# A change to a kernel

A Trainium2 kernel in raw Bass. Each change is traced through the code before it is run; then its result is given, and at the end why.

## The inputs

From the reference program:

~~~python
D_MODEL = 1024
BATCH = 1
SEQ = 256
DEPTH = 2
N_MIXERS = 2
N_SSM_LAYERS = (DEPTH + 1) // 2
N_ATTN_LAYERS = DEPTH // 2
RMS_EPS = 1e-6
SSM_GROUP = 16
SSM_GROUPS = D_MODEL // SSM_GROUP
SSM_STATE = 64
STEP_MIN = 1e-3
STEP_MAX = 1e-1
ATTN_HEAD_DIM = 64
ATTN_HEADS = D_MODEL // ATTN_HEAD_DIM
DILATED_GROUPS = ((128, 1), (512, 4), (2048, 16))
N_DIL_GROUPS = len(DILATED_GROUPS)
QKV_COLS = N_DIL_GROUPS * 3 * ATTN_HEADS * ATTN_HEAD_DIM
ATTN_BLOCK = 128
ROPE_THETA = 10000.0
PEER_HEADS = 8
PEER_N_KEYS = 128
PEER_N_EXPERTS = PEER_N_KEYS * PEER_N_KEYS
PEER_KEY_DIM = 256
PEER_HALF = PEER_KEY_DIM // 2
PEER_TOPK = 16
PEER_CHUNK = 128
kernel_name = "hybrid_s5_dilated_attn_peer"
_drawn_inputs = setup_inputs
def setup_inputs(seed: int = 0) -> dict:
    key = jax.random.key(seed)
    ks = jax.random.split(key, 20)
    f32 = jnp.float32
    nrm = jax.random.normal
    nA, nB = N_SSM_LAYERS, N_ATTN_LAYERS
    G, P, H = SSM_GROUPS, SSM_STATE, SSM_GROUP
    x = nrm(ks[0], (BATCH, SEQ, D_MODEL), f32)
    norm_mix = 1.0 + 0.02 * nrm(ks[1], (DEPTH, D_MODEL), f32)
    norm_ffn = 1.0 + 0.02 * nrm(ks[2], (DEPTH, D_MODEL), f32)
    norm_final = 1.0 + 0.02 * nrm(ks[3], (D_MODEL,), f32)
    s5_lam_re = -0.5 + 0.01 * nrm(ks[4], (nA, G, P), f32)
    s5_lam_im = jnp.pi * jnp.arange(P, dtype=f32) + 0.01 * nrm(ks[5], (nA, G, P), f32)
    s5_log_step = jax.random.uniform(ks[6], (nA, G), f32,
                                     minval=math.log(STEP_MIN), maxval=math.log(STEP_MAX))
    s5_b_re = nrm(ks[7], (nA, G, P, H), f32) * (2 * H) ** -0.5
    s5_b_im = nrm(ks[8], (nA, G, P, H), f32) * (2 * H) ** -0.5
    s5_c_re = nrm(ks[9], (nA, G, H, P), f32) * (2 * P) ** -0.5
    s5_c_im = nrm(ks[10], (nA, G, H, P), f32) * (2 * P) ** -0.5
    s5_d = nrm(ks[11], (nA, D_MODEL), f32)
    s5_w_glu = nrm(ks[12], (nA, D_MODEL, 2 * D_MODEL), f32) * D_MODEL ** -0.5
    attn_w_qkv = nrm(ks[13], (nB, D_MODEL, QKV_COLS), f32) * D_MODEL ** -0.5
    attn_w_o = nrm(ks[14], (nB, ATTN_HEADS * ATTN_HEAD_DIM, D_MODEL), f32) * (
        ATTN_HEADS * ATTN_HEAD_DIM) ** -0.5
    peer_w_q = nrm(ks[15], (DEPTH, D_MODEL, PEER_HEADS * PEER_KEY_DIM), f32) * D_MODEL ** -0.5
    peer_sub_keys = nrm(ks[16], (DEPTH, PEER_HEADS, 2, PEER_N_KEYS, PEER_HALF), f32) * PEER_HALF ** -0.5
    peer_u = nrm(ks[17], (DEPTH, PEER_N_EXPERTS, D_MODEL), f32) * D_MODEL ** -0.5
    peer_v = nrm(ks[18], (DEPTH, PEER_N_EXPERTS, D_MODEL), f32) * PEER_HEADS ** -0.5
    return {"x": x, "norm_mix": norm_mix, "norm_ffn": norm_ffn, "norm_final": norm_final,
            "s5_lam_re": s5_lam_re, "s5_lam_im": s5_lam_im, "s5_log_step": s5_log_step,
            "s5_b_re": s5_b_re, "s5_b_im": s5_b_im, "s5_c_re": s5_c_re, "s5_c_im": s5_c_im,
            "s5_d": s5_d, "s5_w_glu": s5_w_glu, "attn_w_qkv": attn_w_qkv, "attn_w_o": attn_w_o,
            "peer_w_q": peer_w_q, "peer_sub_keys": peer_sub_keys, "peer_u": peer_u,
            "peer_v": peer_v}
def setup_inputs(seed=0):
    import zlib
    import numpy as np
    out = dict(_drawn_inputs(seed))
    spreads = {}
    factors = {}
    for name, (base, spread) in spreads.items():
        noise = np.random.default_rng([zlib.crc32(name.encode()), seed]).standard_normal(out[name].shape)
        drawn = base * np.exp(spread * noise) if base else spread * noise
        out[name] = __import__('jax').numpy.asarray(drawn.astype(out[name].dtype))
    for name, factor in factors.items():
        out[name] = (out[name] * factor).astype(out[name].dtype)
    return out
~~~

## The kernel

This version passes the check below. Parts that the changes do not touch are left out, as marked.

~~~python
from contextlib import ExitStack
import numpy as np
import concourse.bass as bass
from concourse import mybir
F32 = mybir.dt.float32
U32 = mybir.dt.uint32
ALU = mybir.AluOpType
ACT = mybir.ActivationFunctionType
AX = mybir.AxisListType
P = 128
D = 1024
SEQ = 256
NC = SEQ // P
KT = D // P
EPS = 1e-6
GROUPS, STATE, GH = 64, 64, 16
PAIRS = GROUPS // 2
PPT = PAIRS // KT
HEADS, DH = 16, 64
DILATED = ((128, 1), (512, 4), (2048, 16))
NG = len(DILATED)
PH, NKEYS, TOPK = 8, 128, 16
QUARTERS = 4
QH, QHP = PH // QUARTERS, 2 * PH // QUARTERS
QSTEPS = QH * TOPK
HP = 2 * PH
STEPS = PH * TOPK
RING = 8
PAIRS_G = STEPS // 2
QUAD = 4
TG = P // QUAD
QUADS = STEPS // QUAD
QPQ = QUADS // QUARTERS
BLOCK = 512
NH = HEADS // 2
NEG = -3.0e38
MASKED = -8.0e30
TWO_PI = 6.283185
HALF_PI = 1.5707963
ROUND = 12582912.0
# ... lines 41 to 43 left out
C_ID, C_RAMP, C_IOTA, C_COS, C_SIN, C_REP, C_ALL = 0, 128, 256, 272, 400, 528, 656
M_AT = (0, NG * P)
M_ALL = NG * P + NG * 2 * P
A_WORDS = 15872
def item(layer, c, i):
    if layer == 0:
        return i - WQ0 if c == 0 else WT0 + i
    return WT0 + ITEMS0 + ITEMS1 * c + i
def norm_event(layer, c, ffn):
    return 4 * layer + 2 * c + ffn
def build(nc, x, gains, lam, b_in, c_out, d_skip, w_glu, w_qkv, w_o, w_q, keys, experts, consts,
          masks, out):
    ctx = ExitStack()
    with ctx:
        def sb(name, shape, dt=F32):
            return ctx.enter_context(nc.sbuf_tensor(name, shape, dt))
        def sem(name):
            return ctx.enter_context(nc.semaphore(name))
        X = sb("X", [P, NC, D])
        H = sb("H", [P, D])
# ... lines 64 to 76 left out
        S = sb("S", [P, 2, 2, TG])
# ... lines 78 to 87 left out
        ps = ctx.enter_context(nc.psum_tensor("ps", [P, 8, 512], F32))
# ... lines 89 to 92 left out
        own = con[:, C_REP:C_REP + TG]
        def banks(a, b):
            return ps[:, a:b, :].rearrange("p b n -> p (b n)")
        def view(t, at, *shape):
            n = int(np.prod(shape))
            v = t[:, at:at + n]
            if len(shape) == 2:
                v = v.rearrange("p (a b) -> p a b", a=shape[0])
            if len(shape) == 3:
                v = v.rearrange("p (a b c) -> p a b c", a=shape[0], b=shape[1])
            return v
        def spread(ap, axis, shape):
            return ap.unsqueeze(axis).to_broadcast(shape)
        cosT = view(area, 0, PAIRS, P)
        sinT = view(area, 4096, PAIRS, P)
        WB = view(area, 8192, KT, 2, P)
        CW = view(area, 10240, PAIRS, 2, 32)
# ... lines 110 to 113 left out
        MG = [view(area, 12288 + 512 * i, PPT, P) for i in (4, 5)]
        ZR, ZI = [view(hflat, 512 * i, PPT, P) for i in range(2)]
# ... lines 116 to 141 left out
        MS = view(qs, 0, PPT, P)
# ... lines 143 to 146 left out
        QT = view(area, 9216, NG, 4, P)
        RA = view(area, 10752, BLOCK)
        RB = view(area, 11264, BLOCK)
        RR = [view(area, 11776 + BLOCK * i, BLOCK) for i in range(2)]
        SS = [view(area, 10752 + 768 * i, 768) for i in range(2)]
        PT = [view(area, 12288 + 768 * i, 768) for i in range(2)]
        mask = view(area, 13824, 2 * NG * P)
        O = view(area, 14592, D)
        ring = view(ringmem, 0, RING, 2 * D)
        Hodd = view(area, 6144, 2, D)
        def hrep(phase, j):
            return Hodd[:, j, :] if phase % 2 and j < 2 else Hrep[:, j, :]
# ... lines 159 to 215 left out
        score_copied = sem("score_copied")
        best_ready = sem("best_ready")
        gate_exp = sem("gate_exp")
        sel_ready = sem("sel_ready")
# ... lines 220 to 234 left out
        qk_copied = sem("qk_copied")
        s_done = sem("s_done")
        s_masked = sem("s_masked")
        nmx_ready = sem("nmx_ready")
        p_ready = sem("p_ready")
        p_turned = sem("p_turned")
# ... lines 241 to 249 left out
        class Gather:
            def __init__(self, slot):
                self.slot, self.done = slot, 0
            def at(self, phase, n):
                if phase is None:
                    return
                end = STEPS * phase + 2 * min(n, PAIRS_G)
                while self.done < end:
                    self.slot(self.done)
                    self.done += 1
        def event(ph, i, heads=(0, QH)):
            if ph == 0 and i == 0:
                return heads[1]
            return QUARTERS * ph + i + 2
        FIRST = [(0, 0, (h, h + 1)) for h in range(QH)]
        BANKS0 = (5, 6, 7, 4)
        PARTS0_AT = 4
        ON_POOL = {5: 1, 6: 1}
        ACT_TURNS = 3
        SPREAD_TO = (2, 3, 2, 3, 2, 3, 4, 2)
        SPREAD_BEHIND = (None, None, 0, 1, 2, 3, None, 4)
        TOPK_PARTS = 4
        S5_AT, S5_K = 14, 4
        ROTATE_AT = 16, 18, 22, 26, 30, 34, 38, 42
        GLU_AT, NORM1_AT, WQ_AT = 46, 51, 54
        QKV_AT = 3, 27
        PARTS_AT = (1, 3, 4, 5, 7, 8, 9, 10, 11, 13, 14, 15)
        HEADS_AT = 17
        HALF_AT = 21
        WO_AT = 49
        @block.sync
        def _(sp):
            sp.dma_start(small[:, 0:3, :], lam).then_inc(lam_in, 16)
            sp.dma_start(con[:, 0:C_IOTA], consts[:, 0:C_IOTA]).then_inc(ramp_in, 16)
            sp.dma_start(X[:, 0, :], x[0:P, :]).then_inc(x_in[0], 16)
            sp.dma_start(gain[:, :], gains[0:1, :].to_broadcast([P, D])).then_inc(gain_in, 16)
            sp.dma_start(WB.rearrange("p a b c -> p (a b c)"), b_in).then_inc(wb_in, 16)
            sp.dma_start(craw[:, :, :, :], c_out).then_inc(craw_in, 16)
            sp.dma_start(con[:, C_IOTA:C_ALL], consts[:, C_IOTA:C_ALL]).then_inc(con_in, 16)
            sp.dma_start(skip[:, :], d_skip).then_inc(skip_in, 16)
            sp.dma_start(X[:, 1, :], x[P:2 * P, :]).then_inc(x_in[1], 16)
            def weights(layer, c, first, last):
                for i in range(first, last):
                    n = item(layer, c, i)
                    if layer == 0:
                        src = w_glu[i] if i < WQ0 else w_q[0, i - WQ0]
                    elif i < WO:
                        src = w_qkv[i]
                    elif i < WQ1:
                        src = w_o[i - WO]
                    else:
# ... lines 301 to 306 left out
            def next_gain(e, n):
                sp.wait_ge(normed, e)
                sp.dma_start(gain[:, :], gains[n:n + 1, :].to_broadcast([P, D])).then_inc(gain_in, 16)
            def load_keys(phase, ready, count):
                sp.wait_ge(ready, count)
                sp.dma_start(keysT, keys[phase // NC]).then_inc(keys_in, 16)
# ... lines 313 to 327 left out
            for c in range(NC):
# ... lines 329 to 331 left out
                weights(1, c, 2, 8)
                sp.wait_ge(score_done, event(1 + c, QUARTERS - 1))
                n = NG * P * (c + 1)
                sp.dma_start(mask[:, 0:n], masks[:, M_AT[c]:M_AT[c] + n]).then_inc(mask_in, 16)
                weights(1, c, 8, WO + 1)
                load_keys(2 + c, o_turned, c + 1)
# ... lines 338 to 344 left out
        def _(pe):
            def slot(s):
# ... lines 347 to 351 left out
                pe.wait_ge(s_ready, u + 1)
                if n == 0 and phase:
                    pe.wait_ge(peer_done, phase)
                for half in range(2):
# ... lines 356 to 362 left out
            def spread_block(phase, u, bank, behind):
                j, half = divmod(u, 2)
                rows_j = slice(TG * j, TG * (j + 1))
                if behind is not None:
                    pe.wait_ge(hrep_ready, 2 * QUAD * phase + behind + 1)
                pe.matmul(ps[:, bank, :], rep[rows_j, :], H[rows_j, half * 512:(half + 1) * 512],
                          start=True, stop=True, skip_group_check=True).then_inc(h_spread, 1)
            def spread_first():
                pe.wait_ge(normed, norm_event(0, 0, 1) + 1)
                for u in range(2 * QUAD):
                    spread_block(0, u, u % 4, u - 4 if u >= 4 else None)
            def spread_next(phase, blocks):
                for u in blocks:
                    if SPREAD_TO[u] == 4:
                        pe.wait_ge(best_ready, event(phase, 0))
                    spread_block(phase, u, SPREAD_TO[u], SPREAD_BEHIND[u])
            def phase_end(phase):
                g.at(phase, PAIRS_G - 2)
                spread_next(phase + 1, (4, 5))
                g.at(phase, PAIRS_G - 1)
                spread_next(phase + 1, (6,))
                g.at(phase, PAIRS_G)
                spread_next(phase + 1, (7,))
            def turn(src, event):
                pe.wait_ge(normed, event + 1)
                for k in range(KT):
                    last = pe.transpose(ps[:, 2 + k // 4, (k % 4) * P:(k % 4 + 1) * P],
                                        src[:, k * P:(k + 1) * P], ident)
                last.then_inc(turned, 1)
            def turn_halves(src, event, use):
                for half in range(2):
                    if half == 0:
                        pe.wait_ge(h_half, use + 1)
                    else:
                        pe.wait_ge(normed, event + 1)
                    for k in range(4 * half, 4 * half + 4):
                        last = pe.transpose(ps[:, 2 + half, (k % 4) * P:(k % 4 + 1) * P],
                                            src[:, k * P:(k + 1) * P], ident)
                    if half == 0:
                        last.then_inc(half_turned, 1)
                last.then_inc(turned, 1)
            def project(n, bank, act):
                pe.wait_ge(w_in[n % 2], 16 * (n // 2 + 1))
                for k in range(KT):
                    last = pe.matmul(ps[:, bank, :], act[:, k, :], wt[:, n % 2, k, :], start=(k == 0),
                                     stop=(k == KT - 1))
                last.then_inc(w_used, 1)
            def project_turned(n, bank, second_half=None, parts=(0, 1, 2, 3), done=None, w=None):
                if w is None:
                    pe.wait_ge(w_in[n % 2], 16 * (n // 2 + 1))
                    w = wt[:, n % 2]
                for k in range(KT):
                    if k == KT // 2 and second_half is not None:
                        pe.wait_ge(hT_ready, second_half + 1)
                    for m in parts:
                        last = pe.matmul(ps[:, bank, m * P:(m + 1) * P], w[:, k, m * P:(m + 1) * P],
                                         hT[:, k, :], start=(k == 0 and m == parts[0]), stop=(k == KT - 1),
                                         skip_group_check=True)
                last.then_inc(done or w_used, 1)
            def peer_scores(gphase, layer, c, at_norm, at_wq):
                e, ph = norm_event(layer, c, 1), NC * layer + c
                g.at(gphase, at_norm + 2)
                turn(H, e)
                for i in range(QUARTERS + 1):
                    g.at(gphase, at_wq + i)
                    if i == 0:
                        pe.wait_ge(hT_ready, e + 1)
                    if i < 2:
                        spread_next(ph, (2 * i, 2 * i + 1))
                    if i < QUARTERS:
                        project_turned(item(layer, c, (WQ0, WQ1)[layer] + i), 4 + i)
                    if i == 1:
                        pe.wait_ge(keys_in, 16 * (ph + 1))
                    if i >= 1:
                        pe.wait_ge(q_copied, event(ph, i - 1))
                        for m in range(QHP):
                            hp = QHP * (i - 1) + m
                            last = pe.matmul(ps[:, 3 + i, m * P:(m + 1) * P], qT[:, (i - 1) % 2, m, :],
                                             keysT[:, hp, :], start=True, stop=True,
                                             skip_group_check=True)
                        last.then_inc(score_done, 1)
            def s5_bu(c, k):
                u = KT * c + k
                if k >= 1:
                    pe.wait_ge(bu_used, u)
                if k == KT // 2:
                    pe.wait_ge(hT_ready, norm_event(0, c, 0) + 1)
                for r in range(2):
                    for q in range(PPT):
                        quad = slice(32 * q, 32 * (q + 1))
                        last = pe.matmul(ps[:, 4 + q, r * P:(r + 1) * P], WB[quad, k, r, :],
                                         hT[quad, k, :], start=True, stop=True, skip_group_check=True)
                last.then_inc(bu_ready, 1)
            def open_y():
                pe.transpose(ps[:, 2, 0:P], ident, ident).then_inc(y_open, 1)
# ... lines 458 to 491 left out
            def glu_rest(k):
                return pe.matmul(ps[:, 4, 0:P], gT[:, k, :], wglu[1][:, k, 384:512], start=(k == 0),
                                 stop=(k == KT - 1), skip_group_check=True)
            def first_scores():
# ... lines 496 to 498 left out
                def score(count, bank, i, parts=(0, 1, 2, 3)):
                    pe.wait_ge(q_copied, count)
                    for m in parts:
                        last = pe.matmul(ps[:, bank, m * P:(m + 1) * P], qT[:, i % 2, m, :],
                                         keysT[:, QHP * i + m, :], start=True, stop=True,
                                         skip_group_check=True)
                    last.then_inc(score_done, 1)
# ... lines 506 to 511 left out
                score(2, BANKS0[0], 0, (2, 3))
                pe.wait_ge(best_ready, 1)
                for i in (2, 3):
                    pe.wait_ge(wq_in[i - 2], 16)
# ... lines 516 to 523 left out
            def layer0(gphase, c):
# ... lines 525 to 529 left out
                else:
                    turn(H, e)
                    g.at(gphase, S5_AT)
                    pe.wait_ge(hT_ready, e + 1)
                    pe.wait_ge(best_ready, event(0, QUARTERS - 1))
                s5_bu(c, 0)
                open_y()
                for k in range(KT):
# ... lines 538 to 540 left out
                    g.at(gphase, ROTATE_AT[k] + 2)
                    if c == 0 and k == KT - 1:
                        pe.wait_ge(bu_used, KT)
                        for n in range(k - 1):
                            glu_rest(n)
                    if c == 0 and k:
                        glu_first(k - 1)
                    if c == 0 and k == KT - 1:
                        glu_rest(k - 1)
                    s5_y(c, k)
                if c == 0:
                    glu_first(KT - 1)
                    first_scores()
                    return
                for i in range(4):
                    g.at(gphase, GLU_AT + i)
                    if i == 0:
                        pe.wait_ge(y_gelu, KT * (c + 1))
                    project(item(0, c, GLU + i), 4 + i, gT)
                peer_scores(gphase, 0, c, NORM1_AT, WQ_AT)
            def attn_turn(n):
                m = 2 * (n // 3) + n % 3
                pe.wait_ge(roped, m + 1)
                if m >= 2:
                    pe.wait_ge(qk_copied, m - 1)
                for j in range(4):
                    last = pe.transpose(ps[:, 4 + m % 2, j * P:(j + 1) * P],
                                        RR[m % 2][:, j * P:(j + 1) * P], ident)
                last.then_inc(qk_turned, 1)
            def attn_s(c, half, h):
                u = HEADS * c + NH * half + h
                rows = slice(DH * (h % 2), DH * (h % 2 + 1))
                if h >= 2 - c:
                    pe.wait_ge(s_masked, u - 1 + c)
                for gr in range(NG):
                    for kb in range(c + 1):
                        at = (1 - c) * 512 * (u % 2) + (gr * (c + 1) + kb) * P
                        kt = K0[rows, gr, 4 * half + h // 2, :] if kb == 0 else K1[rows, gr, h // 2, :]
                        last = pe.matmul(ps[:, 2 + at // 512, at % 512:at % 512 + P],
                                         QT[rows, gr, h // 2, :], kt, start=True, stop=True,
                                         skip_group_check=True)
                last.then_inc(s_done, 1)
            def attn_pt(c, half, h):
                u = HEADS * c + NH * half + h
                pe.wait_ge(p_ready, u + 1)
                if u:
                    pe.wait_ge(pT_copied, u)
                for j in range(NG * (c + 1)):
                    last = pe.transpose(ps[:, 5 + j // 4, (j % 4) * P:(j % 4 + 1) * P],
                                        SS[u % 2][:, j * P:(j + 1) * P], ident)
                last.then_inc(p_turned, 1)
            def attn_pv(c, half, h):
                u = HEADS * c + NH * half + h
                pe.wait_ge(pT_copied, u + 1)
                if h == 0 and u:
                    pe.wait_ge(o_scaled, 2 * c + half)
                n = NG * (c + 1)
                for j in range(n):
                    gr, kb = divmod(j, c + 1)
                    vv = (V0[:, gr, (NH * half + h) * DH:(NH * half + h + 1) * DH] if kb == 0 else
                          V1[:, gr, h * DH:(h + 1) * DH])
                    last = pe.matmul(ps[:, 7, h * DH:(h + 1) * DH], PT[u % 2][:, j * P:(j + 1) * P], vv,
                                     start=(j == 0), stop=(j == n - 1), skip_group_check=True)
                last.then_inc(pv_done, 1)
            def layer1(gphase, c):
# ... lines 606 to 609 left out
                for half in range(2):
                    base = QKV_AT[half]
                    for j in range(11):
                        g.at(gphase, base + j)
                        n = 9 * (2 * c + half) + j
                        if j < 9:
                            if j == 0 and half == 0:
                                pe.wait_ge(hT_ready, e + 1)
                            if j == 0 and half == 1:
                                pe.wait_ge(s_masked, HEADS * c + NH)
                            if j >= 2 and j % 3 == 1:
                                pe.wait_ge(acc_v, (n - 2) // 3 + 1)
                            elif j >= 2:
                                pe.wait_ge(acc_roped, 2 * ((n - 2) // 3) + (n - 2) % 3 + 1)
                            project(item(1, c, QKV + 9 * half + j), 2 + j % 2, hT)
                        if j == 2 and half == 0:
                            pe.wait_ge(best_ready, event(c + 1, 1))
                        if j >= 2 and (j - 2) % 3 < 2:
                            attn_turn(n - 2)
                    base = HEADS_AT + HALF_AT * half
                    for i in range(NH + 3):
                        g.at(gphase, base + i)
                        if i == 0:
                            pe.wait_ge(best_ready, event(c + 1, QUARTERS - 1))
                            pe.wait_ge(qk_copied, 6 * (2 * c + half + 1))
                            pe.wait_ge(acc_roped, 6 * (2 * c + half + 1))
                            pe.wait_ge(acc_v, 3 * (2 * c + half + 1))
                        if 2 <= i < NH + 2:
                            attn_pt(c, half, i - 2)
                        if i >= 3:
                            attn_pv(c, half, i - 3)
                        if i < NH:
                            attn_s(c, half, i)
                g.at(gphase, WO_AT)
                pe.wait_ge(o_scaled, 2 * (c + 1))
                for k in range(KT):
                    last = pe.transpose(ps[:, 2 + k // 4, (k % 4) * P:(k % 4 + 1) * P],
                                        O[:, k * P:(k + 1) * P], ident)
                last.then_inc(o_turned, 1)
                for i in range(2):
                    g.at(gphase, WO_AT + 1 + i)
                    if i == 0:
                        pe.wait_ge(oT_ready, c + 1)
                    project(item(1, c, WO + i), 4 + i, gT)
                peer_scores(gphase, 1, c, WO_AT + 3, WO_AT + 7)
            pe.wait_ge(ramp_in, 16)
            layer0(None, 0)
            layer0(0, 1)
            phase_end(0)
            layer1(1, 0)
            phase_end(1)
            layer1(2, 1)
            phase_end(2)
            g.at(3, PAIRS_G)
        @block.scalar
        def _(act):
            steps = [0]
            def link(ins):
                steps[0] += 1
                ins.then_inc(act_step, 1)
                act.wait_ge(act_step, steps[0])
            def slot(s):
# ... lines 672 to 676 left out
                if at % QSTEPS == 1:
                    act.wait_ge(idx_ready, event(phase, at // QSTEPS, (0, 1)))
                if phase == 0 and at == QSTEPS // QH + 1:
                    act.wait_ge(idx_ready, event(0, 0))
                if u >= 2:
                    act.wait_ge(v_pe, u - 1)
# ... lines 683 to 696 left out
            def copy_block(phase, u, bank):
                j, half = divmod(u, 2)
                act.wait_ge(h_spread, 2 * QUAD * phase + u + 1)
                act.copy(hrep(phase, j)[:, half * 512:(half + 1) * 512], ps[:, bank, :]).then_inc(hrep_ready, 1)
            def spread_h():
                for u in range(2 * QUAD):
                    copy_block(0, u, u % 4)
            def copy_next(phase, blocks):
                for u in blocks:
                    copy_block(phase, u, SPREAD_TO[u])
            def phase_end(phase):
                g.at(phase, PAIRS_G)
                act.wait_ge(dots_ready, PAIRS_G * (phase + 1))
                copy_next(phase + 1, (4, 5, 6))
                g.at(phase + 1, 1)
                copy_next(phase + 1, (7,))
            def root(e):
                act.wait_ge(var_ready, e + 1)
                act.activation(stat[:, 2:3], stat[:, 1:2], ACT.Sqrt).then_inc(root_ready, 1)
            def copy_turn(dst, src_ready, count, done):
                act.wait_ge(src_ready, count)
                act.copy(dst[:, :, :].rearrange("p k t -> p (k t)"), banks(2, 4)).then_inc(done, 1)
            def copy_half(half, event, use):
                if half == 0:
                    act.wait_ge(half_turned, use + 1)
                    act.copy(hT[:, 0:4, :].rearrange("p k t -> p (k t)"), ps[:, 2, :]).then_inc(half_copied, 1)
                else:
                    act.wait_ge(turned, event + 1)
                    act.copy(hT[:, 4:8, :].rearrange("p k t -> p (k t)"), ps[:, 3, :]).then_inc(hT_ready, 1)
            def peer_scores(gphase, layer, c, at_norm, at_wq):
                e, ph = norm_event(layer, c, 1), NC * layer + c
                g.at(gphase, at_norm + 1)
                root(e)
                g.at(gphase, at_norm + 3)
                copy_turn(hT, turned, e + 1, hT_ready)
                for i in range(QUARTERS):
                    g.at(gphase, at_wq + 1 + i)
                    if i < 2:
                        copy_next(ph, (2 * i, 2 * i + 1))
                    act.wait_ge(w_used, item(layer, c, (WQ0, WQ1)[layer] + i) + 1)
                    if i >= 2:
                        act.wait_ge(score_done, event(ph, i - 2))
                    act.copy(qT[:, i % 2].rearrange("p k t -> p (k t)"),
                             ps[:, 4 + i, :]).then_inc(q_copied, 1)
                g.at(gphase, at_wq + 1 + TOPK_PARTS)
                gate_quarter(ph, 0)
            def gate_quarter(ph, i, heads=(0, QH), apart=None):
                e = event(ph, i, heads)
                act.wait_ge(best_ready, e)
                act.activation(gex[:, heads[0]:heads[1]], gex[:, heads[0]:heads[1]],
                               ACT.Exp).then_inc(gate_exp, 1)
                if apart:
                    g.at(*apart)
                width = QPQ // QH * (heads[1] - heads[0])
                n, at = QPQ * i + QPQ // QH * heads[0], TOPK * heads[0]
                act.wait_ge(sel_ready, e)
                for j in range(QUAD):
                    for r in range(QUAD):
                        last = act.copy(lay[TG * r:TG * (r + 1), ph % NC, :, j, n:n + width],
                                        sel[TG * j:TG * (j + 1), :, at + width * r:at + width * (r + 1)])
                    if e == 1:
                        link(last)
                        act.copy(rows[:, 0, j, 0:width],
                                 lay[:, 0, 0, j, 0:width]).then_inc((first_rows, idx_ready)[j == QUAD - 1], 1)
                if e == 1:
                    return
                link(last)
                act.copy(rows[:, ph % NC, :, n:n + width],
                         lay[:, ph % NC, 0, :, n:n + width]).then_inc(idx_ready, 1)
            def other_gates(ph, apart):
                for i in range(1, QUARTERS):
                    g.at(ph, apart * (TOPK_PARTS * i - 1) + 1)
                    gate_quarter(ph, i)
# ... lines 770 to 782 left out
            def spread_mag(k):
                if k >= 2:
                    act.wait_ge(zi_ready, k - 1)
                act.copy(MG[k % 2][:, :, 1:P], mag[:, PPT * k:PPT * (k + 1)].unsqueeze(2).to_broadcast(
                    [P, PPT, P - 1])).then_inc(mg_ready, 1)
            def table(k):
                q = slice(PPT * k, PPT * (k + 1))
                if k == 0:
                    act.wait_ge(tab_dve, 1)
                else:
                    act.wait_ge(tab_pool, k)
                link(act.activation(cosT[:, q, :], sinT[:, q, :], ACT.Abs))
                act.activation(cosT[:, q, :], cosT[:, q, :], ACT.Sin, bias=half_pi[:, 0:1], scale=-TWO_PI)
                act.activation(sinT[:, q, :], sinT[:, q, :], ACT.Sin, scale=TWO_PI).then_inc(tab_act, 1)
            def place_c():
                for w, scale in enumerate((1.0, -1.0)):
                    act.wait_ge(c_ready, w + 1)
                    for a in range(2):
                        half = slice(STATE * a, STATE * (a + 1))
                        act.activation(CW[half, :, w, GH * a:GH * (a + 1)], tmpc[half, w], ACT.Copy,
                                       scale=scale).then_inc(cw_ready, 1)
            def base_y(c, k):
                act.activation(ps[:, 2, 0:P], hT[:, k, :], ACT.Copy,
                               scale=skip[:, k:k + 1]).then_inc(y_base, 1)
            def gelu_y(c, k):
                u = KT * c + k
                act.wait_ge(y_ready, u + 1)
                act.activation(gT[:, k, :], ps[:, 2, 0:P], ACT.Gelu_apprx_tanh).then_inc(y_gelu, 1)
                if k + 1 < KT:
                    act.wait_ge(y_gelu, u + 1)
                    base_y(c, k + 1)
            def spread_step(k):
                if k:
                    act.wait_ge(scanned, k)
                act.copy(MS[:, :, 1:P], mag[:, PPT * k:PPT * (k + 1)].unsqueeze(2).to_broadcast(
                    [P, PPT, P - 1])).then_inc(ms_ready, 1)
            def first_layer0():
# ... lines 820 to 852 left out
                def copy_q(i, bank, parts=slice(0, QHP)):
                    act.copy(qT[:, i % 2, parts].rearrange("p k t -> p (k t)"),
                             ps[:, bank, P * parts.start:P * parts.stop]).then_inc(q_copied, 1)
# ... lines 856 to 874 left out
                copy_turn(hT, turned, norm_event(0, 1, 0) + 1, hT_ready)
                for i in range(1, QUARTERS):
                    g.at(0, PARTS0_AT + TOPK_PARTS * i - 1)
                    gate_quarter(0, i, apart=(0, PARTS0_AT + TOPK_PARTS * i))
            def layer0(gphase, c):
# ... lines 880 to 892 left out
                act.wait_ge(w_used, item(0, c, GLU + 4))
                act.activation(sig, banks(6, 8), ACT.Sigmoid).then_inc(sig_ready, 1)
                peer_scores(gphase, 0, c, NORM1_AT, WQ_AT)
            def exp_p(c, half, h):
                u, n = HEADS * c + NH * half + h, NG * P * (c + 1)
                act.wait_ge(nmx_ready, u + 1)
                act.activation(SS[u % 2][:, 0:n], SS[u % 2][:, 0:n], ACT.Exp, bias=nmx[:, u:u + 1],
                               scale=DH ** -0.5, accum_out=den[:, u:u + 1]).then_inc(p_ready, 1)
            def copy_pt(c, half, h):
                u, n = HEADS * c + NH * half + h, NG * P * (c + 1)
                act.wait_ge(p_turned, u + 1)
                if u >= 2:
                    act.wait_ge(pv_done, u - 1)
                act.copy(PT[u % 2][:, 0:n], banks(5, 7)[:, 0:n]).then_inc(pT_copied, 1)
            def layer1(gphase, c):
                e = norm_event(1, c, 0)
                g.at(gphase, 2)
                copy_turn(hT, turned, e + 1, hT_ready)
                for half in range(2):
                    base = QKV_AT[half]
                    for j in range(9 + 3):
                        g.at(gphase, base + j)
                        if half == 0 and base + j in PARTS_AT[3::4]:
                            gate_quarter(c + 1, PARTS_AT.index(base + j) // TOPK_PARTS + 1,
                                         apart=(gphase, base + j + 1))
                        if j >= 1 and j <= 9 and (j - 1) % 3 == 2:
                            act.wait_ge(w_used, item(1, c, QKV + 9 * half + j))
                            gr = (j - 1) // 3
                            dst = V0[:, gr, half * BLOCK:(half + 1) * BLOCK] if c == 0 else V1[:, gr, :]
                            act.copy(dst, ps[:, 2 + (j - 1) % 2, :]).then_inc(acc_v, 1)
                        if j >= 3 and (j - 3) % 3 < 2:
                            gr, k = divmod(j - 3, 3)
                            m = 6 * (2 * c + half) + 2 * gr + k
                            act.wait_ge(qk_turned, m + 1)
                            dst = (QT[:, gr] if k == 0 else
                                   K0[:, gr, 4 * half:4 * half + 4, :] if c == 0 else K1[:, gr])
                            act.copy(dst.rearrange("p m t -> p (m t)"), ps[:, 4 + m % 2, :]).then_inc(qk_copied, 1)
                    base = HEADS_AT + HALF_AT * half
                    if half == 0:
                        g.at(gphase, PARTS_AT[-1])
                        gate_quarter(c + 1, QUARTERS - 1, apart=(gphase, PARTS_AT[-1] + 1))
                    for i in range(1, NH + 3):
                        g.at(gphase, base + i)
                        if i - 1 < NH:
                            exp_p(c, half, i - 1)
                        if i >= 3:
                            copy_pt(c, half, i - 3)
                g.at(gphase, WO_AT + 1)
                copy_turn(gT, o_turned, c + 1, oT_ready)
                peer_scores(gphase, 1, c, WO_AT + 3, WO_AT + 7)
            act.wait_ge(lam_in, 16)
            act.activation(step, small[:, 2, :], ACT.Exp).then_inc(lam_act, 1)
            act.wait_ge(lam_dve, 1)
            act.activation(mag, xr, ACT.Exp).then_inc(lam_act, 1)
            act.wait_ge(lam_dve, 2)
            act.activation(sn, frac, ACT.Sin, scale=TWO_PI).then_inc(lam_act, 1)
            act.wait_ge(zeroed, 6)
            link(act.activation(absf, frac, ACT.Abs))
            act.activation(cs, absf, ACT.Sin, bias=half_pi[:, 0:1], scale=-TWO_PI).then_inc(lam_act, 1)
            root(0)
            first_layer0()
            layer0(0, 1)
            phase_end(0)
            root(norm_event(1, 0, 0))
            layer1(1, 0)
            phase_end(1)
            root(norm_event(1, 1, 0))
            layer1(2, 1)
# ... lines 961 to 967 left out
        def _(pool):
# ... lines 969 to 975 left out
            def link(ins):
                steps[0] += 1
                ins.then_inc(pool_step, 1)
                pool.wait_ge(pool_step, steps[0])
            def turns(k):
                q, shape = slice(PPT * k, PPT * (k + 1)), [P, PPT, P]
                pool.tensor_tensor(sinT[:, q, :], spread(ramp, 1, shape), spread(frac[:, q], 2, shape),
                                   ALU.mult).then_inc(x_ready, 1)
            def part_of_turn(k):
                q = slice(PPT * k, PPT * (k + 1))
                if k > ACT_TURNS:
                    pool.wait_ge(x_ready, k - ACT_TURNS)
                pool.wait_ge(whole_ready, k)
                pool.tensor_tensor(sinT[:, q, :], sinT[:, q, :], cosT[:, q, :],
                                   ALU.subtract).then_inc(tab_pool, 1)
            def c_planes_re():
                pool.wait_ge(craw_in, 16)
                pool.wait_ge(coef_ready, 1)
                shape = [P, PAIRS, GH]
                re, im = spread(cre, 2, shape), spread(cim, 2, shape)
                pool.tensor_tensor(tmpc[:, 0], craw[:, 0], re, ALU.mult)
                link(pool.tensor_tensor(tmpc[:, 1], craw[:, 1], im, ALU.mult))
            def c_planes_im():
                shape = [P, PAIRS, GH]
                re, im = spread(cre, 2, shape), spread(cim, 2, shape)
                pool.tensor_tensor(tmpc[:, 0], tmpc[:, 0], tmpc[:, 1], ALU.subtract).then_inc(c_ready, 1)
                pool.wait_ge(c_ready, 1)
                pool.tensor_tensor(tmpc[:, 1], craw[:, 0], im, ALU.mult)
                pool.wait_ge(prod_ready, 1)
                link(pool.tensor_tensor(craw[:, 1], craw[:, 1], re, ALU.mult))
                pool.tensor_tensor(tmpc[:, 1], tmpc[:, 1], craw[:, 1], ALU.add).then_inc(c_ready, 1)
            def products(k):
                co, si = [t[:, PPT * k:PPT * (k + 1), :] for t in (cosT, sinT)]
                if ON_POOL[k] == 2:
                    pool.tensor_tensor(Q2, si, ZR, ALU.mult)
                pool.tensor_tensor(Q4, co, ZI, ALU.mult).then_inc(pool_prod, 1)
                pool.wait_ge(pool_prod, k - min(ON_POOL) + 1)
            def last_state(k):
                q, end = slice(PPT * k, PPT * (k + 1)), slice(P - 1, P)
                pool.tensor_tensor(z0re[:, q].unsqueeze(2), Q1[:, :, end], Q3[:, :, end], ALU.add)
                pool.tensor_tensor(z0im[:, q].unsqueeze(2), Q2[:, :, end], Q4[:, :, end],
                                   ALU.add).then_inc(z0_ready, 1)
# ... lines 1018 to 1032 left out
            for s in range(2 * NC * STEPS):
# ... lines 1034 to 1037 left out
                if at % QSTEPS == (QUAD - 1 if s < QUAD else 0):
                    pool.wait_ge(idx_ready, event(phase, at // QSTEPS, (0, 1)))
                if phase == 0 and at == QSTEPS // QH:
                    pool.wait_ge(idx_ready, event(0, 0))
                if s in (4, 6):
                    pool.wait_ge(wq_used, s // 2 - 1)
# ... lines 1044 to 1050 left out
        def _(v):
            steps = [0]
            def link(ins):
                steps[0] += 1
                ins.then_inc(dve, 1)
                v.wait_ge(dve, steps[0])
            def slot(s):
# ... lines 1058 to 1061 left out
                if not second:
                    if at % QSTEPS == 0:
                        v.wait_ge(idx_ready, event(phase, at // QSTEPS, (0, 1)))
                    if u >= 2:
                        v.wait_ge(gelu_ready, u - 1)
# ... lines 1067 to 1075 left out
            def peer_end(phase):
                c = phase % NC
                g.at(phase, PAIRS_G)
                if phase + 1 < 2 * NC:
                    g.at(phase + 1, 1)
                v.wait_ge(v_pe, PAIRS_G * (phase + 1))
                v.tensor_tensor(X[:, c, :], X[:, c, :], banks(0, 2), ALU.add).then_inc(peer_done, 1)
            def norm_sum(c):
                link(v.tensor_tensor_reduce(gflat, X[:, c, :], X[:, c, :], 1.0, 0.0, ALU.mult,
                                            ALU.add, stat[:, 0:1]))
                v.tensor_scalar(stat[:, 1:2], stat[:, 0:1], 1.0 / D, EPS, ALU.mult,
                                ALU.add).then_inc(var_ready, 1)
            def norm_scale(c, e, done, h_free, count):
                v.wait_ge(root_ready, e + 1)
                link(v.reciprocal(stat[:, 3:4], stat[:, 2:3]))
                v.wait_ge(gain_in, 16 * (min(e, 8) + 1))
                if count:
                    v.wait_ge(h_free, count)
                v.scalar_tensor_tensor(out=H[:, :], in0=X[:, c, :], scalar=stat[:, 3:4],
                                       in1=gain[:, :], op0=ALU.mult, op1=ALU.mult).then_inc(done, 1)
            def norm(gphase, start, c, e, done, h_free, count):
                norm_sum(c)
                g.at(gphase, start + 1)
                norm_scale(c, e, done, h_free, count)
# ... lines 1100 to 1112 left out
            def s5_lambda():
                v.wait_ge(lam_in, 16)
                v.wait_ge(lam_act, 1)
                v.tensor_tensor(xr, lre, step, ALU.mult).then_inc(lam_dve, 1)
                link(v.tensor_tensor(turn, lim, step, ALU.mult))
                link(v.tensor_scalar(turn, turn, 1.0 / (2.0 * np.pi), None, ALU.mult))
                link(v.tensor_scalar(whole, turn, ROUND, -ROUND, ALU.add, ALU.add))
                v.tensor_tensor(frac, turn, whole, ALU.subtract).then_inc(lam_dve, 1)
                v.wait_ge(lam_dve, 2)
            def s5_tables():
                v.wait_ge(ramp_in, 16)
                for k in range(1):
                    q = slice(PPT * k, PPT * (k + 1))
                    shape = [P, PPT, P]
                    link(v.tensor_tensor(sinT[:, q, :], spread(ramp, 1, shape),
                                         spread(frac[:, q], 2, shape), ALU.mult))
                    link(v.tensor_scalar(cosT[:, q, :], sinT[:, q, :], ROUND, -ROUND, ALU.add, ALU.add))
                    v.tensor_tensor(sinT[:, q, :], sinT[:, q, :], cosT[:, q, :],
                                    ALU.subtract).then_inc(tab_dve, 1)
# ... lines 1132 to 1148 left out
            def tile_of(t, k):
                return t[:, PPT * k:PPT * (k + 1), :]
# ... lines 1151 to 1262 left out
            def top_k(gphase, start, ph, i, heads=(0, QH)):
                for part in range(TOPK_PARTS):
                    g.at(gphase, start + part)
                    top_k_part(ph, i, part, heads)
            def top_k_part(ph, i, part, heads=(0, QH)):
                (best_of_halves, sum_pairs, best_of_sums, find_experts)[part](ph, i, heads)
            def best_of_halves(ph, i, heads):
                bank = 4 + i if ph else 4 if heads == (0, 1) else BANKS0[i]
                sc = ps[:, bank, :].rearrange("p (a n) -> p a n", a=QHP)
                if ph == 0 and i == 0:
                    v.wait_ge(con_in, 16)
                v.wait_ge(score_done, event(ph, i, heads) if ph or i == 0 else event(0, QUARTERS - 1))
                halves = range(2 * heads[0], 2 * heads[1])
                for m in halves:
# ... lines 1277 to 1298 left out
            def best_of_sums(ph, i, heads):
# ... lines 1300 to 1311 left out
                v.tensor_tensor(gex[:, hs], best[:, hs],
                                best[:, hs, 0:1].to_broadcast([P, heads[1] - heads[0], TOPK]),
                                ALU.subtract).then_inc(best_ready, 1)
                for h in range(*heads):
                    last = v.max_index(pos[:, h, 8:16], best[:, h, 8:16], cand2[:, h, :])
                link(last)
            def find_experts(ph, i, heads):
                e, nh = event(ph, i, heads), heads[1] - heads[0]
                ihalves = itopf.rearrange("p (h two) k -> p h two k", two=2)
                hs, steps = slice(*heads), slice(TOPK * heads[0], TOPK * heads[1])
# ... lines 1322 to 1345 left out
            def other_quarters(ph, apart, at=1):
                for i in range(1, QUARTERS):
                    for part in range(TOPK_PARTS):
                        g.at(ph, apart * (TOPK_PARTS * (i - 1) + part) + at)
                        top_k_part(ph, i, part)
            def rope(c, half, j):
                n = 9 * (2 * c + half) + j
                m = 2 * (n // 3) + n % 3
                v.wait_ge(w_used, item(1, c, QKV + 9 * half + j) + 1)
                shape = [P, NH, DH]
                acc, ra, rb, rr = [t.rearrange("p (h e) -> p h e", h=NH)
                                   for t in (ps[:, 2 + j % 2, :], RA, RB, RR[m % 2])]
                cos = con[:, C_COS + DH * c:C_COS + DH * (c + 1)]
                sin = con[:, C_SIN + DH * c:C_SIN + DH * (c + 1)]
                if m:
                    v.wait_ge(roped, m)
                v.tensor_tensor(ra, acc, spread(cos, 1, shape), ALU.mult)
                v.tensor_tensor(rb, acc, spread(sin, 1, shape), ALU.mult).then_inc(acc_roped, 1)
                v.wait_ge(acc_roped, m + 1)
                if m >= 2:
                    v.wait_ge(qk_turned, m - 1)
                lo, hi = slice(0, DH // 2), slice(DH // 2, DH)
                v.tensor_tensor(rr[:, :, lo], ra[:, :, lo], rb[:, :, hi], ALU.subtract)
                v.tensor_tensor(rr[:, :, hi], ra[:, :, hi], rb[:, :, lo], ALU.add).then_inc(roped, 1)
            def attn_mask(c, half, h):
                u, n = HEADS * c + NH * half + h, NG * P * (c + 1)
                v.wait_ge(s_done, u + 1)
                if u >= 2:
                    v.wait_ge(p_turned, u - 1)
                at = (1 - c) * 512 * (u % 2)
                v.tensor_tensor_reduce(SS[u % 2][:, 0:n], banks(2, 4)[:, at:at + n], mask[:, 0:n],
                                       1.0, NEG, ALU.add, ALU.max, mx[:, u:u + 1]).then_inc(s_masked, 1)
                v.wait_ge(s_masked, u + 1)
                v.tensor_scalar(nmx[:, u:u + 1], mx[:, u:u + 1], -(DH ** -0.5), None,
                                ALU.mult).then_inc(nmx_ready, 1)
            def attn_scale(c, half):
                u = HEADS * c + NH * half
                v.wait_ge(pv_done, u + NH)
                v.wait_ge(p_ready, u + NH)
                link(v.reciprocal(rden[:, u:u + NH], den[:, u:u + NH]))
                v.tensor_tensor(O[:, half * BLOCK:(half + 1) * BLOCK].rearrange("p (h e) -> p h e", h=NH),
                                ps[:, 7, :].rearrange("p (h e) -> p h e", h=NH),
                                spread(rden[:, u:u + NH], 2, [P, NH, DH]), ALU.mult).then_inc(o_scaled, 1)
            def layer1(gphase, c):
                norm(gphase, 0, c, norm_event(1, c, 0), normed, h_spread, 2 * QUAD * (2 + c))
                for half in range(2):
                    base = QKV_AT[half]
                    for n in range(1 if half == 0 else base + 1, (PARTS_AT[-1] + 1, base + 11)[half]):
                        g.at(gphase, n)
                        if half == 0 and n in PARTS_AT:
                            i, part = divmod(PARTS_AT.index(n), TOPK_PARTS)
                            top_k_part(gphase, i + 1, part)
                        j = n - base - 2
                        if 0 <= j < 9 and j % 3 < 2:
                            rope(c, half, j)
                    base = HEADS_AT + HALF_AT * half
                    if half == 0:
                        v.wait_ge(mask_in, 16 * (c + 1))
                    for i in range(1, NH + 1):
                        g.at(gphase, base + i)
                        attn_mask(c, half, i - 1)
                    g.at(gphase, base + (NH + 2) + 1)
                    attn_scale(c, half)
                g.at(gphase, WO_AT + 3)
                v.wait_ge(w_used, item(1, c, WO + 2))
                v.tensor_tensor(X[:, c, :], X[:, c, :], banks(4, 6), ALU.add).then_inc(wo_done, 1)
                v.wait_ge(wo_done, c + 1)
                norm(gphase, WO_AT + 3, c, norm_event(1, c, 1), normed, None, 0)
                top_k(gphase, WO_AT + 9, 2 + c, 0)
            s5_lambda()
            s5_tables()
# ... lines 1417 to 1436 left out
def _constants():
# ... lines 1438 to 1441 left out
    con[:, C_REP:C_REP + P] = np.tile(np.eye(TG), (QUAD, QUAD))
    inv = np.float32(10000.0) ** (-np.arange(DH // 2, dtype=np.float32) / np.float32(DH // 2))
    ang = np.arange(SEQ, dtype=np.float32)[:, None] * inv.astype(np.float32)[None, :]
    for c in range(NC):
        a = np.tile(ang[c * P:(c + 1) * P], (1, 2))
# ... lines 1447 to 1458 left out
    def by_state(t):
        return t.reshape(PAIRS, 2, STATE).transpose(1, 2, 0).reshape(P, PAIRS)
# ... lines 1461 to 1468 left out
    def by_item(w):
        n = w.shape[1] // BLOCK
        return w.reshape(KT, P, n, BLOCK).transpose(2, 1, 0, 3).reshape(n, P, KT * BLOCK)
# ... lines 1472 to 1488 left out
def kernel(**inputs):
# ... lines 1490 to 1494 left out
    ap = {k: nc.dram_tensor(k, a.shape, mybir.dt.from_np(a.dtype), kind="ExternalInput").ap()
          for k, a in arrays.items()}
    out = nc.dram_tensor("out", (SEQ, D), F32, kind="ExternalOutput").ap()
# ... lines 1498 to 1502 left out
~~~

## The check

Each version is built for the chip and then run in the instruction-level simulator with its race detector on. The run must end, and the outputs must be finite and agree with the reference within bounds. A version can fail by a data race, a semaphore race, a deadlock, NaN or inf, wrong values, a read of memory that it has not written, or a refusal by the build. The simulator fills memory that was never written with NaN and refuses most reads of bytes that still belong to an earlier tile.

## Change 1, to the kernel above

~~~diff
--- before.py
+++ after.py
@@ -272,11 +272,11 @@
         S5_AT, S5_K = 14, 4
         ROTATE_AT = 16, 18, 22, 26, 30, 34, 38, 42
         GLU_AT, NORM1_AT, WQ_AT = 46, 51, 54
-        QKV_AT = 3, 27
+        QKV_AT = 3, 24
         PARTS_AT = (1, 3, 4, 5, 7, 8, 9, 10, 11, 13, 14, 15)
-        HEADS_AT = 17
+        HEADS_AT = 14
         HALF_AT = 21
-        WO_AT = 49
+        WO_AT = 46
         @block.sync
         def _(sp):
             sp.dma_start(small[:, 0:3, :], lam).then_inc(lam_in, 16)
@@ -570,11 +570,13 @@
             def attn_s(c, half, h):
                 u = HEADS * c + NH * half + h
                 rows = slice(DH * (h % 2), DH * (h % 2 + 1))
-                if h >= 2 - c:
-                    pe.wait_ge(s_masked, u - 1 + c)
+                if h >= 2:
+                    pe.wait_ge(s_masked, u - 1)
+                if c and h:
+                    pe.wait_ge(s_done, u)
                 for gr in range(NG):
                     for kb in range(c + 1):
-                        at = (1 - c) * 512 * (u % 2) + (gr * (c + 1) + kb) * P
+                        at = (512, 768)[c] * (u % 2) + (gr * (c + 1) + kb) * P
                         kt = K0[rows, gr, 4 * half + h // 2, :] if kb == 0 else K1[rows, gr, h // 2, :]
                         last = pe.matmul(ps[:, 2 + at // 512, at % 512:at % 512 + P],
                                          QT[rows, gr, h // 2, :], kt, start=True, stop=True,
@@ -630,16 +632,18 @@
                     for i in range(NH + 3):
                         g.at(gphase, base + i)
                         if i == 0:
-                            pe.wait_ge(best_ready, event(c + 1, QUARTERS - 1))
                             pe.wait_ge(qk_copied, 6 * (2 * c + half + 1))
                             pe.wait_ge(acc_roped, 6 * (2 * c + half + 1))
                             pe.wait_ge(acc_v, 3 * (2 * c + half + 1))
+                            attn_s(c, half, 0)
+                        if i + 1 < NH:
+                            attn_s(c, half, i + 1)
+                        if i == 2:
+                            pe.wait_ge(best_ready, event(c + 1, QUARTERS - 1))
                         if 2 <= i < NH + 2:
                             attn_pt(c, half, i - 2)
                         if i >= 3:
                             attn_pv(c, half, i - 3)
-                        if i < NH:
-                            attn_s(c, half, i)
                 g.at(gphase, WO_AT)
                 pe.wait_ge(o_scaled, 2 * (c + 1))
                 for k in range(KT):
@@ -1372,8 +1376,8 @@
                 v.wait_ge(s_done, u + 1)
                 if u >= 2:
                     v.wait_ge(p_turned, u - 1)
-                at = (1 - c) * 512 * (u % 2)
-                v.tensor_tensor_reduce(SS[u % 2][:, 0:n], banks(2, 4)[:, at:at + n], mask[:, 0:n],
+                at = (512, 768)[c] * (u % 2)
+                v.tensor_tensor_reduce(SS[u % 2][:, 0:n], banks(2, 5)[:, at:at + n], mask[:, 0:n],
                                        1.0, NEG, ALU.add, ALU.max, mx[:, u:u + 1]).then_inc(s_masked, 1)
                 v.wait_ge(s_masked, u + 1)
                 v.tensor_scalar(nmx[:, u:u + 1], mx[:, u:u + 1], -(DH ** -0.5), None,
~~~

### Trace

1. The diff in order.
- Constants: `QKV_AT` (3, 27) to (3, 24), `HEADS_AT` 17 to 14, `WO_AT` 49 to 46. These only move `g.at` interleave points.
- `attn_s` waits: `h >= 2 - c` with `s_masked >= u - 1 + c` becomes `h >= 2` with `s_masked >= u - 1`. A wait `s_done >= u` is added for c = 1, h > 0.
- `attn_s` placement: c = 1 now uses column offset `768 * (u % 2)` from bank 2. It was 0.
- PE head loop: S(0) and S(1) are issued at i = 0, then S(i+1) at trip i, before `attn_pt` and `attn_pv`. The last-quarter `best_ready` wait moves from i = 0 to i = 2 and falls in every half.
- `attn_mask`: the same offsets, read through `banks(2, 5)`.

2. Constants. Half 0 heads run at 14 to 24, its scale at 14+10+1 = 25, and half 1's QKV base is 24 with the DVE starting at 25. Half 1 heads run from 35 to 45, its scale at 46, and `WO_AT` is 46. Before, the chain was 17, 27, 28, 38, 48, 49, 49, so every distance from the heads onward is kept. The tail reaches `WO_AT + 9` = 55 through 58, below PAIRS_G = 64. `g.at` never goes backward, because it only advances `done`.

3. What shifts relative to `PARTS_AT`, whose last entry is 15? On the DVE the half-0 loop is `range(1, 16)`, so the last `top_k_part` comes at 15 and mask(0) follows `g.at(15)`. On ACT, `gate_quarter(c + 1, 3, apart=(gphase, 16))` comes before `exp_p(0)`, so ACT must finish pairs 0..15 first.
Can that hang? The DVE does mask(0) after `g.at(15)`, then `g.at(16)`, then mask(1), which needs s_done for two heads. The PE issued both at i = 0 after `g.at(14)`. PE trip 1 runs `g.at(15)`, and S(2) needs only mask(0). So pair 15 on ACT has its DVE pair and its `v_pe >= 14`. The bodies of `slot` are only partly printed, so nothing further is claimed about them.

4. The PE chain on a middle trip: at i = 3, `g.at(17)`, then S(4), which waits for mask(2). mask(2) waits `p_turned >= 1` within c = 0, half 0, and that comes from `attn_pt(0)` at i = 2, already issued. At i, S(i+1) needs mask(i-1), which needs transpose i-3 from trip i-1. The last S is S(7) at i = 6. Trips 7 to 10 only transpose and multiply by V. There is no cycle in the printed waits.

5. The moved `best_ready`. At i = 0 and 1 only S is issued, into banks 2, 3 and, for c = 1, 4. Bank 4 held score quarter 0, and `pe.wait_ge(best_ready, event(c + 1, 1))` at j == 2 covers quarters 0 and 1. Banks 6 and 7 are touched first by `attn_pt(0)` at i = 2 and `attn_pv(0)` at i = 3, both behind the moved wait. Closed.

6. Bank 4 as a new S bank: `attn_turn` writes banks 4 and 5, ACT copies them, and `qk_copied >= 6 * (2 * c + half + 1)` at i = 0 waits for all six copies. Half 1's turns come after `s_masked >= HEADS * c + NH`, so the masks of half 0 are finished. That is in order too.

7. The c = 1 layout in numbers. Six blocks of 128 fp32 make 768 columns. Even u: columns 0..767, that is bank 2 whole and bank 3 columns 0..255. Odd u: columns 768..1535, that is bank 3 columns 256..511 and bank 4 whole. No block straddles a bank, and `banks(2, 5)` has 1536 columns, so bounds hold. The bytes of consecutive heads are disjoint, but both live partly in bank 3 on all 128 partitions.

8. Does something keep the PE's write of S(u) in bank 3 away from the DVE's read of S(u-1) there? First trip, c = 1, half 0: u = 16 and 17. S(16) fills banks 2 and 3 and raises `s_done` to 17. S(17) has h = 1, so there is no `s_masked` wait; `pe.wait_ge(s_done, 17)` passes at that same value. Its first block has at = 768, bank 3 column 256.
On the DVE, mask(16) waits `s_done >= 17`, then `tensor_tensor_reduce` reads columns 0..767, bank 3 columns 0..255 included. The same increment releases both, and nothing orders one behind the other.

9. Middle trip: u = 18, h = 2. S(18) waits `s_masked >= 17`, which is mask(16) done, and `s_done >= 18`. Its blocks 4 and 5 go to bank 3 columns 0..255. mask(17) is released by `s_done >= 18` and reads bank 3 columns 256..511. S(18) never waits for mask(17), whose increment is `s_masked` = 18. The last head, u = 31, has the same pattern against mask(30): S(31) waits `s_masked >= 30`, mask(29).

10. Could the added `s_done` wait close this? It orders S(u) after the PE's own S(u-1), not after the DVE's read; indeed it makes S(u) begin when the read becomes eligible. The other links to the DVE at that point, `g.at` among them, cover only work that precedes the mask in the DVE's order (S(16) and S(17) are issued back to back with no `g.at` between). The removed form, `s_masked >= u` for c = 1, was the one that ordered mask(u-1) before S(u).

11. Does sharing a bank matter when the columns differ? The Trainium skill's PSUM page says a TensorE write and a VectorE access to the same bank and 32-partition quadrant collide even at disjoint columns; the hardware does not arbitrate, and readers mostly get wrong data. It asks for guarding by bank and quadrant, not by address. Both accesses here span all four quadrants.

12. c = 0 for comparison: offsets 0 and 512 put consecutive heads in banks 2 and 3 separately, with 384 columns each. S(u) waits for mask(u-2), its own bank's last reader. Clean; likewise the P transposes in banks 5 and 6 wait on `pT_copied`.

13. Weighing. The schedule shift, the moved `best_ready` and the new use of bank 4 hold on the printed lines. What remains is bank 3 in layer 1, c = 1: S(u) written by the PE while the DVE may read S(u-1), with no semaphore between them, first met at u = 17 against mask(16). The bytes are disjoint, so a check by address alone would let it pass; a check by bank should report a PSUM bank conflict. The forecast is a data race of that kind.

Verdict before the run: it fails with a data race (chance of passing: 17 in 100).

### Result

The version failed with a data race.

~~~text
PsumBankConflict: PSUM bank conflict (core 0): DVE READ(ps) and the earlier PE WRITE(ps) both use PSUM bank 3, partitions 0-31, and nothing orders them: the earlier instruction is PE instruction #2002 and engine DVE is only synchronized with PE instructions through #2000.
Prior Instruction I-2672 :  PE Matmult out=[dt.float32@ps_set+1920:[[4096, 128], [1, 128]]] in=[dt.float32@area_set+1021952:[[15872, 64], [1, 128]], dt.float32@area_set+1025024:[[15872, 64], [1, 128]]] start_tensor_calc=True stop_tensor_calc=True tile_size=(64, 128) tile_position=(64, 0) 
Current Instruction I-11618 : DVE TENSOR_TENSOR_REDUCE_ADD_MAX wait:S[p_turned]>=15 out=[dt.float32@area_set+10752:[[15872, 128], [1, 768]], dt.float32@mx_set+16:[[32, 128], [1, 1]]] in=[dt.float32@ps_set+1024:[[4096, 128], [1, 768]], dt.float32@area_set+13824:[[15872, 128], [1, 768]], -300000000000000000000000000000000000000, 1] isa_opcode=174 verify=True op_name=TENSOR_TENSOR_REDUCE_ADD_MAX rd1_en=True subdim=0 shape=CustomDveShape.TTSS imm2=0.0 row=2 perf_max=0 stateful=False 
~~~

## Trying a fix

Step 8 found it: PE #2002 is S(17) block 1 at column 1920, bank 3; DVE's mask(16), waiting `p_turned` 15, reads columns 1024 to 1791. Bank 3's blocks need `s_masked >= u`, placed where mask(u-1)'s own `p_turned` wait can already be met.

~~~diff
--- before.py
+++ after.py
@@ -568,19 +568,23 @@
                                         RR[m % 2][:, j * P:(j + 1) * P], ident)
                 last.then_inc(qk_turned, 1)
-            def attn_s(c, half, h):
+            def attn_s(c, half, h, parts=(0, 1)):
                 u = HEADS * c + NH * half + h
                 rows = slice(DH * (h % 2), DH * (h % 2 + 1))
                 if h >= 2:
                     pe.wait_ge(s_masked, u - 1)
-                if c and h:
-                    pe.wait_ge(s_done, u)
-                for gr in range(NG):
-                    for kb in range(c + 1):
-                        at = (512, 768)[c] * (u % 2) + (gr * (c + 1) + kb) * P
-                        kt = K0[rows, gr, 4 * half + h // 2, :] if kb == 0 else K1[rows, gr, h // 2, :]
-                        last = pe.matmul(ps[:, 2 + at // 512, at % 512:at % 512 + P],
-                                         QT[rows, gr, h // 2, :], kt, start=True, stop=True,
-                                         skip_group_check=True)
-                last.then_inc(s_done, 1)
+                for part in parts:
+                    if c and h and part:
+                        pe.wait_ge(s_masked, u)
+                    for gr in range(NG):
+                        for kb in range(c + 1):
+                            at = (512, 768)[c] * (u % 2) + (gr * (c + 1) + kb) * P
+                            if (at // 512 == 1) != (part == 1):
+                                continue
+                            kt = K0[rows, gr, 4 * half + h // 2, :] if kb == 0 else K1[rows, gr, h // 2, :]
+                            last = pe.matmul(ps[:, 2 + at // 512, at % 512:at % 512 + P],
+                                             QT[rows, gr, h // 2, :], kt, start=True, stop=True,
+                                             skip_group_check=True)
+                if 1 in parts:
+                    last.then_inc(s_done, 1)
             def attn_pt(c, half, h):
                 u = HEADS * c + NH * half + h
@@ -637,6 +641,8 @@
                             pe.wait_ge(acc_v, 3 * (2 * c + half + 1))
                             attn_s(c, half, 0)
+                        if c and 0 < i < NH:
+                            attn_s(c, half, i, (1,))
                         if i + 1 < NH:
-                            attn_s(c, half, i + 1)
+                            attn_s(c, half, i + 1, (0,) if c else (0, 1))
                         if i == 2:
                             pe.wait_ge(best_ready, event(c + 1, QUARTERS - 1))
~~~

For c = 1, trip i finishes S(i) in bank 3 after mask(i-1), then starts S(i+1) in bank 2 or 4 only, the bank that mask(i) does not read. mask(i-1) needs only transpose i-3, issued a trip earlier, so no wait closes a cycle. `s_done` still rises once per head, and c = 0 keeps its order. The risk is a fault elsewhere in the moved schedule, hidden behind this one and resting on left-out lines. Chance of passing: 84 in 100.

The patched version passed the check.

The run confirms that the reported pair is ordered and that the patched version ends without deadlock, with the moved constants and the moved `best_ready`; it was not run on a chip. The patch cures the fault. For c = 1 it gives up issuing bank 3's blocks a head ahead. "needs only transpose i-3" is false: mask(i-1) also waits for `s_done`, and at trips 1 and 2 its transpose belongs to the previous half. The PE issues S(i-1) and that transpose before trip i, so neither wait closes a cycle.

## Why change 1 failed

The rule goes by bank and quadrant, not by address, as the message and the Trainium skill's PSUM page both have it. Before the change every c = 1 head began at offset 0, and from h = 1 on the wait for `s_masked` at u let the DVE's read end before the next write began.

A chip can be harmed where the two accesses overlap in time: that page measures PE write against VectorE read in one bank and quadrant, disjoint columns included, as error 1004 with mostly wrong reads. This kernel on a chip: not run.

The trace in hindsight. Step 8 decided it, naming exactly the reported pair; step 11 supplied the bank rule.

Step 12 is false in "P transposes in banks 5 and 6" for c = 0: there are 3 transposes, `5 + j // 4` is 5 each time, so bank 5 alone; two banks occur only at c = 1, with 6. Step 5 has the same slip where it says that `attn_pt(0)` touches bank 6: at c = 0 it does not, and the step's conclusion about the moved wait still stands.

Step 3's "`v_pe >= 14`" rests on the left-out definition of `u` in `slot`; `PAIRS_G * (phase + 1)` in `peer_end` makes the count cumulative, so in phases 1 and 2 the value is likely 78 and 142.

The patched version keeps the shifted constants and the moved `best_ready`, and its run ended. That answers step 3's question about a hang for the patched order. The failing version stopped at the conflict, so its own c = 1 order was not run to the end.

To carry over. When a change packs two PSUM buffers closer so that they share a bank in the same quadrant, check that the write of one waits for the engine still reading the other. A wait on the producer's own completion count releases the reader and the next writer together.
